# Reordering of the ScalarE token-major value copy across HGRN2 heads, and rescheduling of VectorE modulation sums in the attention and output phases

A Trainium2 kernel in raw Bass, reviewed for correctness before it was run.

## The reference

~~~python
import math
import jax, jax.numpy as jnp
from jax import lax
import numpy as np
D_MODEL = 1024
BATCH = 1
SEQ = 512
DEPTH = 1
HG_HEADS = 4
HG_KDIM = 128
HG_VDIM = 128
HG_WIDTH = HG_HEADS * HG_VDIM
HG_FDIM = HG_HEADS * HG_KDIM
HG_CHUNK = 64
ATT_HEADS = 4
ATT_HEAD_DIM = 128
ATT_WIDTH = ATT_HEADS * ATT_HEAD_DIM
IDX_HEADS = 8
IDX_DIM = 64
INDEX_TOPK_MAX = 256
QUERY_BLOCK = 128
D_MIX = HG_WIDTH + ATT_WIDTH
ROPE_THETA = 500000.0
ROPE_FRACTION = 4
D_FF = -(-8 * D_MODEL // (3 * 256)) * 256
N_MOD = 6
EPS = 1e-6
IN_SIZES = (HG_FDIM, HG_FDIM, HG_WIDTH, HG_WIDTH,
            ATT_WIDTH, ATT_WIDTH, ATT_WIDTH,
            IDX_HEADS * IDX_DIM, IDX_DIM, IDX_HEADS)
D_IN = sum(IN_SIZES)
kernel_name = "hymba_hgrn2_dsa_block"
def rmsnorm(x, gain):
    xf = x.astype(jnp.float32)
    y = xf * lax.rsqrt(jnp.mean(xf * xf, axis=-1, keepdims=True) + EPS)
    return (y * gain.astype(jnp.float32)).astype(x.dtype)
def layernorm(x, w, b):
    xf = x.astype(jnp.float32)
    mu = jnp.mean(xf, axis=-1, keepdims=True)
    var = jnp.mean(jnp.square(xf - mu), axis=-1, keepdims=True)
    y = (xf - mu) * lax.rsqrt(var + EPS)
    return (y * w.astype(jnp.float32) + b.astype(jnp.float32)).astype(x.dtype)
def partial_rope(x, positions):
    d = x.shape[-1]
    rot = d // ROPE_FRACTION
    half = rot // 2
    inv_freq = ROPE_THETA ** (-jnp.arange(half, dtype=jnp.float32) / half)
    ang = positions.astype(jnp.float32)[..., None] * inv_freq
    cos = jnp.cos(ang)[:, :, None, :]
    sin = jnp.sin(ang)[:, :, None, :]
    xf = x.astype(jnp.float32)
    x1, x2, xp = xf[..., :half], xf[..., half:rot], xf[..., rot:]
    out = jnp.concatenate([x1 * cos - x2 * sin, x2 * cos + x1 * sin, xp], axis=-1)
    return out.astype(x.dtype)
def hgrn2_mixer(q, f_raw, i, g_out, lower_bound, out_norm):
    B, T, _ = q.shape
    nc = T // HG_CHUNK
    dt = q.dtype
    qf = jax.nn.silu(q.astype(jnp.float32)) * HG_KDIM ** -0.5
    f = lower_bound + (1.0 - lower_bound) * jax.nn.sigmoid(f_raw.astype(jnp.float32))
    k = 1.0 - f
    logf = jnp.log(f)
    def chunks(a, d):
        return a.reshape(B, nc, HG_CHUNK, HG_HEADS, d).transpose(1, 0, 3, 2, 4)
    qc, kc = chunks(qf, HG_KDIM), chunks(k, HG_KDIM)
    gc = jnp.cumsum(chunks(logf, HG_KDIM), axis=3)
    vc = chunks(i.astype(jnp.float32), HG_VDIM)
    causal = jnp.tril(jnp.ones((HG_CHUNK, HG_CHUNK), dtype=bool))
    def step(S, inp):
        qb, kb, vb, gb = inp
        o_inter = jnp.einsum('bhtk,bhkv->bhtv', qb * jnp.exp(gb), S)
        diff = gb[:, :, :, None, :] - gb[:, :, None, :, :]
        decay = jnp.exp(jnp.where(causal[None, None, :, :, None], diff, -jnp.inf))
        A = jnp.einsum('bhtk,bhsk,bhtsk->bhts', qb, kb, decay)
        o_intra = jnp.einsum('bhts,bhsv->bhtv', A, vb)
        g_last = gb[:, :, -1]
        S_new = jnp.exp(g_last)[..., None] * S + jnp.einsum(
            'bhsk,bhsv->bhkv', kb * jnp.exp(g_last[:, :, None, :] - gb), vb)
        return S_new, o_inter + o_intra
    S0 = jnp.zeros((B, HG_HEADS, HG_KDIM, HG_VDIM), jnp.float32)
    _, o = lax.scan(step, S0, (qc, kc, vc, gc))
    o = o.transpose(1, 0, 3, 2, 4).reshape(B, T, HG_HEADS, HG_VDIM)
    o = o * lax.rsqrt(jnp.mean(o * o, axis=-1, keepdims=True) + EPS)
    o = o * out_norm.astype(jnp.float32).reshape(HG_HEADS, HG_VDIM)
    o = o.reshape(B, T, HG_WIDTH) * jax.nn.silu(g_out.astype(jnp.float32))
    return o.astype(dt)
def dsa_mixer(q, k, v, q_idx, k_idx, w_idx, positions, k_norm_w, k_norm_b):
    B, T, _ = q.shape
    topk = min(INDEX_TOPK_MAX, T // 4)
    nb = T // QUERY_BLOCK
    q = partial_rope(q.reshape(B, T, ATT_HEADS, ATT_HEAD_DIM), positions)
    k = partial_rope(k.reshape(B, T, ATT_HEADS, ATT_HEAD_DIM), positions)
    v = v.reshape(B, T, ATT_HEADS, ATT_HEAD_DIM)
    q_idx = partial_rope(q_idx.reshape(B, T, IDX_HEADS, IDX_DIM), positions)
    k_idx = layernorm(k_idx, k_norm_w, k_norm_b)
    k_idx = partial_rope(k_idx[:, :, None, :], positions)[:, :, 0, :]
    w_idx = w_idx * (IDX_HEADS ** -0.5 * IDX_DIM ** -0.5)
    key_pos = jnp.arange(T, dtype=jnp.int32)
    gather = jax.vmap(lambda a, ix: a[ix])
    scale = ATT_HEAD_DIM ** -0.5
    def to_blocks(a):
        return a.reshape(B, nb, QUERY_BLOCK, *a.shape[2:]).swapaxes(0, 1)
    def block(args):
        qi, wi, qb, tq = args
        s = jnp.einsum('bqhd,bsd->bqhs', qi, k_idx)
        score = jnp.einsum('bqh,bqhs->bqs', wi, jax.nn.relu(s)).astype(jnp.float32)
        score = jnp.where(key_pos[None, None, :] <= tq[None, :, None], score, -jnp.inf)
        _, idx = lax.top_k(score, topk)
        valid = idx <= tq[None, :, None]
        ks = gather(k, idx)
        vs = gather(v, idx)
        logits = jnp.einsum('bqhd,bqkhd->bhqk', qb, ks).astype(jnp.float32) * scale
        logits = jnp.where(valid[:, None], logits, -jnp.inf)
        p = jax.nn.softmax(logits, axis=-1).astype(vs.dtype)
        return jnp.einsum('bhqk,bqkhd->bqhd', p, vs)
    o = lax.map(block, (to_blocks(q_idx), to_blocks(w_idx), to_blocks(q),
                        key_pos.reshape(nb, QUERY_BLOCK)))
    return o.swapaxes(0, 1).reshape(B, T, ATT_WIDTH)
def setup_inputs(seed: int = 0) -> dict:
    key = jax.random.key(seed)
    ks = jax.random.split(key, 20)
    nrm = lambda k, shape, s: jax.random.normal(k, shape, jnp.float32) * s
    gain = lambda k, shape: 1.0 + 0.02 * jax.random.normal(k, shape, jnp.float32)
    x = nrm(ks[0], (BATCH, SEQ, D_MODEL), 1.0)
    c = nrm(ks[1], (BATCH, D_MODEL), 1.0)
    positions = (jnp.arange(SEQ, dtype=jnp.int32)[None, :]
                 + jax.random.randint(ks[2], (BATCH, 1), 0, 4096, dtype=jnp.int32))
    return {
        "x": x,
        "c": c,
        "positions": positions,
        "w_ada": nrm(ks[3], (DEPTH, D_MODEL, N_MOD * D_MODEL), 0.5 * D_MODEL ** -0.5),
        "b_ada": nrm(ks[4], (DEPTH, N_MOD * D_MODEL), 0.01),
        "norm_pre_mix": gain(ks[5], (DEPTH, D_MODEL)),
        "norm_post_mix": gain(ks[6], (DEPTH, D_MODEL)),
        "norm_pre_ffn": gain(ks[7], (DEPTH, D_MODEL)),
        "norm_post_ffn": gain(ks[8], (DEPTH, D_MODEL)),
        "w_in": nrm(ks[9], (DEPTH, D_MODEL, D_IN), D_MODEL ** -0.5),
        "hgrn_lower_bound": nrm(ks[10], (DEPTH + 1, HG_FDIM), 1.0),
        "hgrn_out_norm": gain(ks[11], (DEPTH, HG_WIDTH)),
        "idx_k_norm_w": gain(ks[12], (DEPTH, IDX_DIM)),
        "idx_k_norm_b": nrm(ks[13], (DEPTH, IDX_DIM), 0.02),
        "w_out": nrm(ks[14], (DEPTH, D_MIX, D_MODEL), D_MIX ** -0.5),
        "w_ffn_in": nrm(ks[15], (DEPTH, D_MODEL, 2 * D_FF), D_MODEL ** -0.5),
        "w_ffn_out": nrm(ks[16], (DEPTH, D_FF, D_MODEL), D_FF ** -0.5),
    }
def reference(x, c, positions, w_ada, b_ada, norm_pre_mix, norm_post_mix, norm_pre_ffn,
              norm_post_ffn, w_in, hgrn_lower_bound, hgrn_out_norm, idx_k_norm_w, idx_k_norm_b,
              w_out, w_ffn_in, w_ffn_out):
    split_points = np.cumsum(IN_SIZES)[:-1].tolist()
    lb_all = jnp.cumsum(jax.nn.softmax(hgrn_lower_bound.astype(jnp.float32), axis=0), axis=0)
    for layer in range(DEPTH):
        mod = jax.nn.silu(c) @ w_ada[layer] + b_ada[layer]
        sh_m, sc_m, gt_m, sh_f, sc_f, gt_f = [m[:, None, :] for m in jnp.split(mod, N_MOD, axis=-1)]
        h = rmsnorm(x, norm_pre_mix[layer]) * (1.0 + sc_m) + sh_m
        proj = h @ w_in[layer]
        (hq, hf, hi, hg, aq, ak, av, iq, ik, iw) = jnp.split(proj, split_points, axis=-1)
        o_hg = hgrn2_mixer(hq, hf, hi, hg, lb_all[layer], hgrn_out_norm[layer])
        o_att = dsa_mixer(aq, ak, av, iq, ik, iw, positions,
                          idx_k_norm_w[layer], idx_k_norm_b[layer])
        y = jnp.concatenate([o_hg, o_att], axis=-1) @ w_out[layer]
        x = x + gt_m * rmsnorm(y, norm_post_mix[layer])
        h = rmsnorm(x, norm_pre_ffn[layer]) * (1.0 + sc_f) + sh_f
        gate, up = jnp.split(h @ w_ffn_in[layer], 2, axis=-1)
        y = (jax.nn.silu(gate) * up) @ w_ffn_out[layer]
        x = x + gt_f * rmsnorm(y, norm_post_ffn[layer])
    return x
_drawn_inputs = setup_inputs
def setup_inputs(seed=0):
    import zlib
    import numpy as np
    out = dict(_drawn_inputs(seed))
    spreads = {}
    factors = {'b_ada': 3.092,
     'norm_pre_mix': 4.832,
     'norm_post_mix': 8.0,
     'norm_pre_ffn': 22.583,
     'norm_post_ffn': 35.699,
     'hgrn_out_norm': 8.0,
     'idx_k_norm_w': 8.0,
     'idx_k_norm_b': 8.0}
    for name, (base, spread) in spreads.items():
        noise = np.random.default_rng([zlib.crc32(name.encode()), seed]).standard_normal(out[name].shape)
        drawn = base * np.exp(spread * noise) if base else spread * noise
        out[name] = __import__('jax').numpy.asarray(drawn.astype(out[name].dtype))
    for name, factor in factors.items():
        out[name] = (out[name] * factor).astype(out[name].dtype)
    return out
~~~

## The kernel before

This version passed the check below.

Parts that the change does not touch are left out, as marked.

~~~python
from contextlib import ExitStack
import numpy as np
import concourse.bass as bass
from concourse import mybir
P = 128
D_MODEL = 1024
SEQ = 512
HG_HEADS = 4
ATT_HEADS = 4
HEAD = 128
IDX_HEADS = 8
IDX_DIM = 64
TOPK = min(256, SEQ // 4)
D_FF = -(-8 * D_MODEL // (3 * 256)) * 256
ROPE_THETA = 500000.0
EPS = 1e-6
KT = D_MODEL // P
TT = SEQ // P
FT = D_FF // P
COL_Q, COL_F, COL_I, COL_G = 0, 512, 1024, 1536
COL_AQ, COL_AK, COL_AV, COL_IQ, COL_IK = 2048, 2560, 3072, 3584, 4096
IK_COLS = IDX_DIM + IDX_HEADS
D_IN = COL_IK + IK_COLS
G_HG, G_ATT, G_OUT, G_FIN = 8, 24, 36, 44
PAIRS, FIRST_PAIR = FT // 2, 2
PLAIN = 2 * FIRST_PAIR
G_WIN = G_FIN + 2 * PLAIN
G_FOUT = G_WIN + 4 * (FT - PLAIN)
QUADS = (FT - 2) // 4
FOUT_OPS = ((1, 0), (1, 1), (1, 2), (5, 0), (1, 3), (5, 1), (1, 4), (5, 2), (6, 0), (5, 3), (6, 1), (5, 4), (6, 2),
            (4, 0), (6, 3), (4, 1), (6, 4), (4, 2), (2, 0), (4, 3), (2, 1), (4, 4), (3, 0), (3, 1), (3, 2), (3, 3),
            (7, 0), (3, 4), (7, 1), (7, 2), (7, 3), (7, 4), (2, 2), (2, 3), (2, 4))
FOUT_AT = {op: n for n, op in enumerate(FOUT_OPS)}
N_OPS = len(FOUT_OPS)
N_GROUPS = G_FOUT + N_OPS + 2
FOUT_BANKS = {1: (6, 7), 2: (6, 7), 5: (4, 5), 7: (4, 5), 6: (0, 1), 3: (0, 1), 4: (2, 3)}
OUT_BANKS = (6, 0, 7, 1, 2, 4, 3, 5)
ACT_PART = {1: 0, 3: 0, 6: 1, 7: 1, 2: 2, 4: 3}
ADD_TO = {1: (0, 1), 5: (1, 1), 6: (1, 0), 3: (0, 1)}
CHAIN = {1: 5, 5: 6, 6: 4, 3: 7}
LOAD_OF = {1: (0, 0), 2: (1, 0), 3: (1, 1)}
RAW_USES = (((1, 0), (5, 0), (6, 0), (4, 0), (3, 2), (7, 2)), ((1, 1), (5, 1), (6, 1), (4, 1), (3, 3), (7, 3)),
# ... lines 43 to 45 left out
RAW_OF = {use: raw for raw, uses in enumerate(RAW_USES) for use in uses}
ADDS = [op for op in FOUT_OPS if op[0] in CHAIN]
ADDED_AS = {(CHAIN[kind], q): n for n, (kind, q) in enumerate(ADDS)}
LOADED_AS = {use: 1 + n for uses in RAW_USES for n, use in enumerate(u for u in uses if u not in ADDED_AS)}
SUMS_AHEAD = {1: 0, 3: 1, 5: 2, 7: 3, 9: 4}
LAST_SUMS_AHEAD = {11: 0, 13: 1, 14: 2, 15: 3, 17: 4}
U_HG, U_ATT, U_OUT, U_FIN, U_FOUT = (2, 2, 2, 2), (6, 6, 6), (10, 10, 10, 6), (12, 12, 12, 8), (23, 23, 23, 19)
ADA_COLS = 512
START_ADA = KT
START_TILES = ((0,), (1,), (2, 3), (4, 5), (6, 7))
START_USED = (1, 2, 4, 6, 8)
SUM_LOADS, SUMS = 12, 24
IDX_COLS = IDX_HEADS * IDX_DIM + IK_COLS
IDX_ORDER = (4, 0, 1, 2, 3)
SCORE_ORDER = [(t, h + 4 * half + 2 * (n > 2)) for half in range(2)
               for n, t in enumerate((1, 2, 3, 1, 2, 3)) for h in range(2)]
SUM_AT = (0, 2, 1, 3)
HALF = SEQ // 2
QUART = KT * P // 2
LEVELS = 10
RUN_STEPS = (0, 7, 16, 23, 29, 31)
LAST_STEPS = (0, 7, 12, 16, 20, 23)
RUN_ROUNDS = ((0,), (1, 2, 3), (4, 5), (6, 7, 8), (9, 10, 11))
FIRST_ROUNDS = ((0, 1), (2, 3, 4), (5, 6, 7), (8, 9, 10), (11, 12, 13))
LAST_ROUNDS = ((0,), (1, 2), (3,), (4, 5, 6), (7, 8))
PARTNER_HEAD = [(r + 16) % 32 for r in range(32)]
PARTNER_IDX = [(r + 8) % 16 if r < 16 else r for r in range(32)]
ROUNDS = TOPK // 8
NEG = -1e30
TAKEN = -3e38
C_BADA, C_PRE_MIX, C_PRE_FFN, C_ONORM, C_LB = 0, 48, 56, 64, 68
N_PRM = 76
def tile_count(i, v, each, more):
    return i * (2 * each) + (each * (v - PLAIN) + more)
def build(nc, x, c, positions, w_ada, b_ada, norm_post_mix, norm_post_ffn, w_in, w_out, w_ffn_in, w_ffn_out, small_rows,
          small_cols, out):
    f32, f32r, u32, i32 = mybir.dt.float32, mybir.dt.float32r, mybir.dt.uint32, mybir.dt.int32
    ALU, ACT = mybir.AluOpType, mybir.ActivationFunctionType
    ds = bass.ds
    ctx = ExitStack()
    with ctx:
        def sb(name, cols, dt=f32, parts=P):
            return ctx.enter_context(nc.sbuf_tensor(name, [parts, cols], dt))
        def sem(name):
            return ctx.enter_context(nc.semaphore(name))
# ... lines 91 to 212 left out
        ps = [ctx.enter_context(nc.psum_tensor(f"ps{b}", [P, SEQ], f32)) for b in range(8)]
# ... lines 214 to 270 left out
        def _(sp):
# ... lines 272 to 422 left out
            def load_fout(use):
                raw = RAW_OF[use]
                if isinstance(use, int):
                    sp.dma_start(out_raw[raw], w_ffn_out[0][use * P:(use + 1) * P, :]).then_inc(raw_loaded[raw], 16)
                else:
# ... lines 428 to 448 left out
        def _(pool):
# ... lines 450 to 490 left out
            def weight_sums(i, v, last_two):
                gate_w, up_w = w_raw[2 * v], w_raw[2 * v + 1]
                if isinstance(i, int) and v == 0:
                    if not last_two:
                        pool.wait_ge(xs_ok, KT)
# ... lines 496 to 521 left out
        def _(sc):
# ... lines 523 to 625 left out
                              ACT.Copy).then_inc(idx_raw, 1)
            copy_idx(0)
            copy_idx(1)
            copy_idx(2)
            sc.wait_ge(ik_mm, 1)
            sc.activation(relu[0], ps[7][:, :], ACT.Square).then_inc(ik_act, 1)
            copy_idx(3)
            copy_idx(4)
            sc.wait_ge(wt_mm, 1)
            sc.activation(w_tok[:, :], ps[4][:, 0:IDX_HEADS * TT], ACT.Copy,
                          scale=float(IDX_HEADS ** -0.5 * IDX_DIM ** -0.5)).then_inc(wt_ok, 1)
            sc.wait_ge(ik_mm, 2)
            sc.activation(relu[1], ps[6][:, :], ACT.Ln, scale=1.0 / IDX_DIM, bias=eps[:, :]).then_inc(ik_act, 1)
            sc.wait_ge(ik_act, 2)
            sc.activation(relu[1], relu[1], ACT.Exp, scale=-0.5).then_inc(ik_act, 1)
            split_hi(2, U_HG[2], G_HG - 1)
            split_hi(3, U_HG[3], G_HG)
            def hg_f(hh):
                sc.wait_ge(group_done, hh * 4 + (G_HG + 1))
                if not (isinstance(hh, int) and hh == 0):
                    sc.wait_ge(lvl_mm, hh * LEVELS + (2 - LEVELS))
                sc.activation(f_, ps[1][:, :], ACT.Sigmoid).then_inc(f_sig, 1)
            def hg_q(hh):
                sc.wait_ge(group_done, hh * 4 + (G_HG + 2))
                sc.activation(q_silu, ps[0][:, :], ACT.Silu).then_inc(q_ok, 1)
            def hg_i(hh):
                sc.wait_ge(group_done, hh * 4 + (G_HG + 3))
                sc.activation(i_t, ps[1][:, :], ACT.Copy).then_inc(i_raw, 1)
                split_hi(0, hh + (U_HG[0] + 1), hh * 4 + (G_HG + 1))
            def hg_g(hh):
                sc.wait_ge(group_done, hh * 4 + (G_HG + 4))
                sc.activation(mix[:, ds(hh * SEQ, SEQ)], ps[0][:, :], ACT.Silu).then_inc(g_ok, 1)
            def hg_next_hi(hh):
                split_hi(1, hh + (U_HG[1] + 1), hh * 4 + (G_HG + 2))
            def level_32(h):
                sc.wait_ge(lvl_mm, h * LEVELS + 7)
                pv = ps[2][:, 0:P].rearrange("p (c t) -> p c t", c=TT)
                sc.activation(at_diag[0:32, :, 32:64], pv[0:32, :, :], ACT.Copy)
                sc.activation(at_diag[64:96, :, 96:128], pv[64:96, :, :], ACT.Copy).then_inc(outer_out, 1)
                sc.wait_ge(lvl_out, h * 6 + 6)
                bv = blk.rearrange("p (c t) -> p c t", c=TT)
                for j in range(4):
                    rows = slice(32 * j, 32 * j + 32)
                    last_copy = sc.activation(at_diag[rows, :, rows], bv[rows, :, :], ACT.Copy)
                last_copy.then_inc(blk_out, 1)
            def level_64(h):
                sc.wait_ge(lvl_mm, h * LEVELS + 8)
                pv = ps[3][:, 0:2 * P].rearrange("p (c t) -> p c t", c=TT)
                sc.activation(at_diag[0:64, :, 64:128], pv[0:64, :, :], ACT.Copy).then_inc(outer_out, 1)
            def outer_levels(h):
                sc.wait_ge(lvl_mm, h * LEVELS + 9)
                sc.activation(att_hg[:, P:2 * P], ps[2][:, 0:P], ACT.Copy)
                sc.activation(att_hg[:, 2 * SEQ + 3 * P:3 * SEQ], ps[2][:, P:2 * P], ACT.Copy).then_inc(outer_out, 1)
                sc.wait_ge(lvl_mm, h * LEVELS + 10)
                sc.activation(att_hg[:, 0:2 * SEQ].rearrange("p (c t) -> p c t", c=2)[:, :, 2 * P:4 * P],
                              ps[3][:, :].rearrange("p (c t) -> p c t", c=2), ACT.Copy).then_inc(outer_out, 1)
            def att_raw(h, js=(0, 1, 2)):
                for j, dst in ((j, (aq, ak, av)[j]) for j in js):
                    sc.wait_ge(group_done, h * 3 + (G_ATT + j + 1))
                    sc.activation(dst, ps[(1, 0, 1)[j]][:, :], ACT.Copy).then_inc(a_raw, 1)
                    if j == 0:
                        split_hi(2, h + U_ATT[2], h * 3 + G_ATT)
                    else:
                        split_hi(j - 1, h + (U_ATT[j - 1] + 1), h * 3 + (G_ATT + j))
            def keep(h, st):
                sc.wait_ge(lvl_ready, h * LEVELS + (st + 1))
                for at, (now, ahead) in enumerate(zip(level_tiles(st), level_tiles(st + 1))):
                    last_copy = sc.activation(level_halves(ahead, 1 << (st - 1))[:, :, at, :],
                                              level_halves(now, 1 << (st - 1))[:, :, at, :], ACT.Copy)
                last_copy.then_inc(lvl_kept, 1)
            def hg_body(h, last):
                sc.wait_ge(iv_mm, h + 1)
                sc.activation(i_tok, ps[6][:, :], ACT.Copy).then_inc(iv_ok, 1)
                keep(h, 2)
                if not last:
                    nc.scalar.preload_act_table_set("sigmoid_and_others")
                if last:
                    keep(h, 4)
                    att_raw(0, (0,))
                    keep(h, 6)
                    att_raw(0, (1,))
                    level_32(h)
                else:
                    split_hi(2, h + 1 + U_HG[2], h * 4 + (G_HG + 3))
                    keep(h, 4)
                    hg_f(h + 1)
                    hg_q(h + 1)
                    keep(h, 6)
                    split_hi(3, h + 1 + U_HG[3], h * 4 + (G_HG + 4))
                    level_32(h)
                    hg_i(h + 1)
                level_64(h)
                outer_levels(h)
                sc.wait_ge(o_mm, h + 1)
                sc.activation(o_sq, ps[7][:, :], ACT.Square).then_inc(osq_ok, 1)
                if last:
                    att_raw(0, (2,))
                else:
                    sc.wait_ge(osq_ok, h * 2 + 1)
                    sc.activation(o_hi, o_sq, ACT.Copy).then_inc(osq_ok, 1)
                    hg_g(h + 1)
                nc.scalar.preload_act_table_set("natural_log_exp_and_others")
                if not last:
                    hg_next_hi(h + 1)
                sc.wait_ge(oss_mm, h + 1)
                sc.activation(o_rstd, ps[4][:, :], ACT.Ln, scale=1.0 / HEAD, bias=eps[:, :]).then_inc(oln_ok, 1)
                sc.wait_ge(oln_ok, h + 1)
                sc.activation(o_rstd, o_rstd, ACT.Exp, scale=-0.5).then_inc(ors_ok, 1)
            sc.activation(hg_par[:, :].rearrange("p (h n) -> p h n", n=3)[:, :, 1], lb_diff[:, :],
                          ACT.Sigmoid).then_inc(lb_ok, 1)
            def relu_four(first):
                for at in range(first, first + 4):
                    n = first + SUM_AT[at % 4]
                    t = SCORE_ORDER[n][0]
                    sc.wait_ge(sc_mm, n + 1)
                    if first:
                        sc.wait_ge(sc_acc, at - 3)
                    sc.activation(relu[n % 4][:, 0:P * (t + 1)], ps[2 + n % 4][:, 0:P * (t + 1)],
                                  ACT.Relu).then_inc(sc_relu, 1)
            hg_f(0)
            relu_four(0)
            sines(0)
            relu_four(4)
            hg_q(0)
            sc.wait_ge(small, 1)
            sc.wait_ge(f_sig, 1)
            sc.activation(f_w, f_, ACT.Identity, scale=hg_par[:, 0:1], bias=hg_par[:, 1:2]).then_inc(f_ok, 1)
            for first in range(8, 24, 4):
                relu_four(first)
                if first == 8:
                    sc.wait_ge(f_ok, 1)
                    sc.activation(k_b, f_w, ACT.Copy, scale=float(-HEAD ** -0.5),
                                  bias=float(HEAD ** -0.5)).then_inc(lvl_ready, 1)
            hg_i(0)
            sc.activation(ones_r[:, :], ones[:, :], ACT.Copy).then_inc(gate_hi_ok, 1)
            hg_g(0)
            hg_next_hi(0)
            sc.wait_ge(gate_zero, 2)
            with sc.Fori(0, HG_HEADS - 1) as h:
                hg_body(h, False)
            hg_body(HG_HEADS - 1, True)
            def split_x_hi(k):
                tile_k = slice(k * SEQ, (k + 1) * SEQ)
                sc.activation(h_hi[:, tile_k], mix[:, tile_k], ACT.Copy).then_inc(xs_hi, 1)
            def att_body(h, last):
                if last:
                    for k in range(4):
                        split_x_hi(k)
                        if k in (1, 2):
                            split_hi(1 + k, U_OUT[1 + k], G_OUT)
                sc.wait_ge(v_mm, h + 1)
                sc.activation(av_tok, ps[6][:, :], ACT.Copy).then_inc(v_ok, 1)
                def put_pt(t):
                    sc.wait_ge(pt_mm, h * 4 + (t + 1))
                    sc.activation(pt.rearrange("p (s t) -> p s t", s=TT)[:, 0:t + 1, t * P:(t + 1) * P],
                                  ps[7 - t % 2 if last else 4 + t % 2][:, 0:P * (t + 1)].rearrange(
                                      "p (s t) -> p s t", s=t + 1),
                                  ACT.Copy).then_inc(pt_ok, 1)
                for t in range(TT):
                    sc.wait_ge(nm_ok, h * 4 + (t + 1))
                    sc.activation(probs[t], probs[t], ACT.Exp, bias=nmx[:, t:t + 1], scale=float(HEAD ** -0.5),
                                  accum_out=rs[:, t:t + 1]).then_inc(exp_ok, 1)
                    if t == 1 and not last:
                        att_raw(h + 1, (0,))
                    if t >= 2:
                        put_pt(t - 2)
                    if last and t == 2:
                        sc.wait_ge(sum_used, KT)
                        sc.activation(first_hi[:, :], sum_gate_mix, ACT.Copy).then_inc(gate_hi_ok, 1)
                if not last:
                    att_raw(h + 1, (1,))
                put_pt(2)
                put_pt(3)
                if not last:
                    att_raw(h + 1, (2,))
# ... lines 801 to 883 left out
            def win_tile(i, v, next_hi):
                bank = 4 - 4 * v
                first = isinstance(i, int) and i == FIRST_PAIR and v == 0
                def snap(out, b):
                    sc.activation(out, ps[bank + b][:, 0:HALF], ACT.Copy).then_inc(snap_ok, 1)
# ... lines 889 to 981 left out
        def _(ve):
            V = nc.vector
# ... lines 984 to 1038 left out
            def clip_angles(kind):
# ... lines 1040 to 1045 left out
                astep(V.tensor_scalar(a, a, 3.1415925, -3.1415925, ALU.min, ALU.max))
            def add_sum(i):
                ve.wait_ge(sum_loaded[i // 2 % 2], 16 * (i // 4 + 1))
                w = sum_slot[i // 2 % 2][:, i % 2 * D_MODEL:(i % 2 + 1) * D_MODEL]
# ... lines 1050 to 1224 left out
            def head_tail(h):
# ... lines 1226 to 1228 left out
                ve.wait_ge(on_ok, h + 1)
                ve.wait_ge(hp_ok, h * 2 + (2 if isinstance(h, int) and h == HG_HEADS - 1 else 3))
                ve.wait_ge(g_ok, h + 1)
                V.scalar_tensor_tensor(out=mix[:, ds(h * SEQ, SEQ)], in0=o_n, scalar=hp_out[:, :],
                                       in1=mix[:, ds(h * SEQ, SEQ)], op0=ALU.mult, op1=ALU.mult).then_inc(hg_out, 1)
                ve.wait_ge(hg_out, h + 1)
            def prepare(h, first=False):
# ... lines 1236 to 1247 left out
                V.tensor_tensor(q_f, q_silu, f_w, ALU.mult).then_inc(lvl_ready, 1)
            def hg_body(h):
                ahead = 0 if isinstance(h, int) and h == 0 else 2
                run_rounds = RUN_ROUNDS
                if isinstance(h, int):
                    run_rounds = {0: FIRST_ROUNDS, HG_HEADS - 1: LAST_ROUNDS}[h]
                def find_eight(n):
                    t = (n + ahead) % 3 + 1
                    if not (isinstance(h, int) and h == 0 and n < 3):
                        wait_apart(top_rep, h * 12 + (n + ahead - 2))
                    V.max(top8[:, 8 * (t - 1):8 * t], sc_t[t]).then_inc(top_max, 1)
                def take_eight(n):
                    t = (n + ahead) % 3 + 1
                    wait_apart(top_max, h * 12 + (n + ahead + 1))
                    V.match_replace(out=sc_t[t], in_to_replace=top8[:, 8 * (t - 1):8 * t], in_values=sc_t[t],
                                    imm_value=TAKEN).then_inc(top_rep, 1)
                if isinstance(h, int) and h == 0:
                    prepare(0, True)
                    split_lo(G_HG + 4, 0)
# ... lines 1267 to 1290 left out
                def take_block(st):
# ... lines 1292 to 1294 left out
                    if st == 0:
                        if not (isinstance(h, int) and h == 0):
                            ve.wait_ge(blk_out, h)
                        V.tensor_tensor(bv, pv, m.to_broadcast([P, TT, 32]), ALU.mult).then_inc(lvl_out, 1)
                    else:
                        wait_apart(lvl_out, h * 6 + st)
                        V.copy_predicated(bv, m.bitcast(u32).to_broadcast([P, TT, 32]), pv).then_inc(lvl_out, 1)
                def next_low(run):
                    if isinstance(h, int) and h == HG_HEADS - 1:
                        if run in (0, 2, 4):
                            split_lo(*{0: (G_ATT + 1, 1), 2: (G_ATT + 2, 2), 4: (G_ATT + 3, 0)}[run])
                    elif run < 4:
                        split_lo(h * 4 + (G_HG + 5 + run), (run + 1) % 4)
                for run, rounds in enumerate(run_rounds):
                    if run == 0:
                        ve.wait_ge(lvl_mm, h * LEVELS + 1)
                        for n in rounds:
                            find_eight(n)
                        take_block(0)
                        for n in rounds:
                            take_eight(n)
                        ve.wait_ge(lvl_mm, h * LEVELS + 2)
                        advance(1)
                        advance(2)
                        take_block(1)
                        if not (isinstance(h, int) and h == 0):
                            head_tail(h - 1)
                        next_low(0)
                        continue
                    if run < 4:
                        ve.wait_ge(lvl_mm, h * LEVELS + (2 * run + 2))
                        advance(2 * run + 1)
                        advance(2 * run + 2)
                    elif not (isinstance(h, int) and h == HG_HEADS - 1):
                        ve.wait_ge(lvl_mm, h * LEVELS + LEVELS)
                        prepare(h + 1)
                    low_first = run == 2 and isinstance(h, int) and h == HG_HEADS - 1
                    if low_first:
                        take_block(2 * run)
                        take_block(2 * run + 1)
                        next_low(run)
                    for n in rounds:
                        find_eight(n)
                    if run < 3 and not low_first:
                        take_block(2 * run)
                        take_block(2 * run + 1)
                    if run == 1:
                        next_low(1)
                    for n in rounds:
                        take_eight(n)
                    if run == 4 and isinstance(h, int) and h == HG_HEADS - 1:
                        ve.wait_ge(lvl_mm, h * LEVELS + LEVELS)
                    if run > 1 and not low_first:
                        next_low(run)
                if isinstance(h, int) and h == HG_HEADS - 1:
                    ve.wait_ge(sin_ok, 4)
                    att_rotate(0)
                    find_eight(9)
                    take_eight(9)
            def att_rotate(h):
                rot = slice(0, 32)
                both, swapped, turned = (t.rearrange("p (two s) -> p two s", two=2) for t in (qk[rot, :], qk_swap[rot, :], qk_cos[rot, :]))
                cos, sin = (t[rot, None, :].to_broadcast([32, 2, SEQ]) for t in (cos_h, sin_h))
                wait_apart(a_raw, h * 3 + 2)
                V.stream_shuffle(qk_swap[rot, :], qk[rot, :], PARTNER_HEAD).then_inc(a_swap, 1)
                V.tensor_tensor(turned, both, cos, ALU.mult)
                ve.wait_ge(a_swap, h + 1)
                V.tensor_tensor(swapped, swapped, sin, ALU.mult).then_inc(a_t, 1)
                ve.wait_ge(a_t, h + 1)
                V.tensor_tensor(both, turned, swapped, ALU.add).then_inc(a_rope, 2)
            hg_body(0)
            with ve.Fori(1, HG_HEADS - 1) as h:
                hg_body(h)
            hg_body(HG_HEADS - 1)
            def att_body(h, first, last):
                sums = ((0, 1, 2), range(3, 8), range(8, 13), (13, 14))[h]
                if first:
                    ve.wait_ge(top_rep, HG_HEADS * 12)
                def normalise(t):
                    ve.wait_ge(exp_ok, h * 4 + (t + 1))
                    V.reciprocal(ri[:, t:t + 1], rs[:, t:t + 1]).then_inc(ri_ok, 1)
                    ve.wait_ge(ri_ok, h * 4 + (t + 1))
                    V.tensor_scalar(probs[t], probs[t], ri[:, t:t + 1], None, ALU.mult).then_inc(p_ok, 1)
                for t in range(TT):
                    if first and t:
                        V.tensor_scalar(bias_t[t], sc_t[t], TAKEN / 2, NEG, ALU.is_gt, ALU.mult).then_inc(bias_ok, 1)
                        ve.wait_ge(bias_ok, t)
                    ve.wait_ge(lg_mm, h * 4 + (t + 1))
                    V.tensor_tensor_reduce(out=probs[t], in0=ps[(4 if last else 2) + t % 2][:, 0:P * (t + 1)],
                                           in1=bias_t[t], scale=1.0, scalar=TAKEN, op0=ALU.add, op1=ALU.max,
                                           accum_out=mx[:, t:t + 1]).then_inc(lg_ok, 1)
                    ve.wait_ge(lg_ok, h * 4 + (t + 1))
                    V.tensor_scalar(nmx[:, t:t + 1], mx[:, t:t + 1], float(-HEAD ** -0.5), None,
                                    ALU.mult).then_inc(nm_ok, 1)
                    if t:
                        normalise(t - 1)
                    if not last and t == 1:
                        split_lo(h * 3 + (G_ATT + 4), 1)
                    if last and t < 3:
                        split_x_lo(t + 1)
                        split_lo(G_OUT + 1 + t, 1 + t)
                    if not last and t == 2:
                        add_sum(sums[0])
                        add_sum(sums[1])
                        split_lo(h * 3 + (G_ATT + 5), 2)
                normalise(TT - 1)
                if first:
                    head_tail(HG_HEADS - 1)
                if not last:
                    for i in sums[2:]:
                        add_sum(i)
                    split_lo(h * 3 + (G_ATT + 6), 0)
                    att_rotate(h + 1)
                if h == ATT_HEADS - 2:
                    split_x_lo(0)
                if last:
                    ve.wait_ge(gate_hi_ok, 2)
                    V.tensor_tensor(first_lo[:, :], sum_gate_mix, first_hi[:, :].bitcast(f32),
                                    ALU.subtract).then_inc(gate_lo_ok, 1)
                    add_sum(sums[0])
                    add_sum(sums[1])
                    ve.wait_ge(post_loaded, 16)
                    for b in range(2):
                        ve.wait_ge(gate_mm, b + 1)
                        V.tensor_tensor(gate_mix[:, b * SEQ:(b + 1) * SEQ], ps[(5, 7)[b]][:, :],
                                        gate_mix[:, b * SEQ:(b + 1) * SEQ], ALU.mult).then_inc(gate_ok, 1)
                ve.wait_ge(pv_mm, h * 4 + 4)
                V.tensor_copy(mix[:, (HG_HEADS + h) * SEQ:(HG_HEADS + h + 1) * SEQ],
                              ps[4 if last else 7][:, :]).then_inc(att_out, 1)
            for h in range(ATT_HEADS):
                att_body(h, h == 0, h == ATT_HEADS - 1)
            def gate_rows(seen, t, gate, halves=(0, 1)):
                for b in (2 * t + half for half in halves):
                    n = 8 * seen + b
                    ve.wait_ge(ysq_ok, n + 1)
                    if n >= 2:
                        ve.wait_ge(res_ok, n - 1)
                    V.tensor_tensor(y_tmp[b % 2], ps[OUT_BANKS[b] if seen else b][:, :], gate[:, (b % 2) * SEQ:(b % 2 + 1) * SEQ],
                                    ALU.mult).then_inc(yt_ok, 1)
            def add_rows(seen, t):
                ve.wait_ge(yrs_ok, TT * seen + t + 1)
                for b in (2 * t, 2 * t + 1):
                    ve.wait_ge(yt_ok, 8 * seen + b + 1)
                    V.scalar_tensor_tensor(out=xr[:, b * SEQ:(b + 1) * SEQ], in0=y_tmp[b % 2],
                                           scalar=rstd[:, 4 + t:5 + t], in1=xr[:, b * SEQ:(b + 1) * SEQ],
                                           op0=ALU.mult, op1=ALU.add).then_inc(res_ok, 1)
            for k in range(4, KT - 1):
                split_x_lo(k)
            for k in range(4, KT):
                add_sum(11 + k)
                split_lo(G_OUT + k, k % 4)
                if k == 4:
                    split_x_lo(KT - 1)
            add_sum(19)
            add_sum(20)
            add_sum(21)
            ve.wait_ge(x_loaded[0], 16 * TT + 16)
            ve.wait_ge(gate_ok, 2)
            for t in range(TT - 1):
                gate_rows(0, t, gate_mix)
                add_rows(0, t)
                if t:
                    norm_rows(1, t - 1)
                if t < 2:
                    add_sum(22 + t)
                if t == 1:
                    split_first_lo()
            gate_rows(0, TT - 1, gate_mix, (0,))
            split_second_lo()
            norm_rows(1, TT - 2)
            gate_rows(0, TT - 1, gate_mix, (1,))
            add_rows(0, TT - 1)
            ve.wait_ge(res_ok, 2 * TT)
            last_half = xr[:, (2 * TT - 1) * SEQ:2 * TT * SEQ]
            V.tensor_tensor_reduce(out=junk_rows[:, SEQ:2 * SEQ], in0=last_half, in1=last_half, scale=1.0 / D_MODEL,
                                   scalar=EPS, op0=ALU.mult, op1=ALU.add, accum_out=ss_last[:, :]).then_inc(ss_half, 1)
            ve.wait_ge(ada_sum, 1)
            V.tensor_tensor(mod[:, 24:40].rearrange("p (s q) -> p s q", s=4),
                            ps[3][:, 0:16].rearrange("p (q s) -> p s q", s=4),
                            prm[:, 24:40].rearrange("p (s q) -> p s q", s=4), ALU.add).then_inc(mod_ok, 1)
            ve.wait_ge(mod_ok, 1)
            V.scalar_tensor_tensor(out=scale_ffn[:, :], in0=mod[:, 32:40], scalar=1.0,
                                   in1=prm[:, C_PRE_FFN:C_PRE_FFN + KT], op0=ALU.add,
                                   op1=ALU.mult).then_inc(scale_ok, 1)
            split_second_rest(2)
            norm_last_rows()
            ve.wait_ge(scale_ok, 1)
            norm_features(24, scale_ffn)
            def plain_swiglu(i, v):
                ve.wait_ge(silu_done[v], i + 1)
                ve.wait_ge(group_done, G_FIN + 4 * i + 2 * v + 2)
                tile = part(act, (2 * i + v) * SEQ)
                V.tensor_tensor(tile, tile, ps[2 * v + 1][:, :], ALU.mult).then_inc(act_ok[v], 1)
            def feature_sum_lo(n):
                ve.wait_ge(ht_hi_ok, n + 1)
                if n == 3:
                    hi, lo, src = (t.rearrange("p (k s) -> p k s", k=4) for t in (
                        h_hi[:, 0:4 * SEQ], h_lo[:, 0:4 * SEQ], ht_32[3]))
                    hi, lo = hi[:, :, HALF:SEQ], lo[:, :, HALF:SEQ]
                else:
                    hi, lo, src = (*(part(t, ht_place[n], 4 * HALF) for t in (ht_hi, ht_lo)), ht_32[n])
                V.tensor_tensor(lo, src, hi.bitcast(f32), ALU.subtract).then_inc(ht_lo_ok, 1)
            def win_lo(i, v, u):
                ve.wait_ge(hi_ok, tile_count(i, v, 4, G_WIN + 1 + u))
                src = win_source(v, u)
                n = src.shape[1]
                V.tensor_tensor(w_lo[u][:, 0:n], src, w_hi[u][:, 0:n].bitcast(f32), ALU.subtract).then_inc(lo_ok, 1)
            def fout_lo(n):
                ve.wait_ge(hi_ok, G_FOUT + n + 1)
                V.tensor_tensor(w_lo[n % 4][:, :], out_raw[RAW_OF[fout_use(n)]], w_hi[n % 4][:, :].bitcast(f32),
                                ALU.subtract).then_inc(lo_ok, 1)
            def fout_act_lo(n):
                ve.wait_ge(xs_hi, KT + n + 1)
                hi, lo = (by_pair(part(t, n % 4 * SEQ)) for t in (ht_hi, ht_lo))
                V.tensor_tensor(lo, fout_features(n), hi.bitcast(f32), ALU.subtract).then_inc(xs_ok, 1)
            def first_sums(q):
                a = quad_parts(q)
                s1 = by_pair(s1_place[q % 2])
                V.tensor_tensor(s1, a[:, :, 3, :], a[:, :, 1, :], ALU.subtract).then_inc(ht_32_ok, 1)
                ve.wait_ge(ht_32_ok, 4 + 2 * q + 1)
                V.tensor_tensor(a[:, :, 1, :], s1, a[:, :, 0, :], ALU.add).then_inc(ht_32_ok, 1)
            def last_sums(q):
                a = quad_parts(q)
                ve.wait_ge(xs_ok, KT + FOUT_AT[6, q] + 1)
# ... lines 1519 to 1655 left out
        def _(te):
# ... lines 1657 to 1817 left out
            for unit in (2, 3, 4):
                k, first = START_TILES[unit][0] - 1, 4 * int(unit == 2)
                idx_high(k, IDX_ORDER[:first])
                start_ada(unit)
# ... lines 1822 to 1829 left out
            def hg_project(hh, start, end):
                for j, k in ((s // KT, s % KT) for s in range(start, end)):
                    if k == 0:
                        te.wait_ge(lo_ok, hh * 4 + (G_HG + j + 1))
                        if j >= 2:
                            te.wait_ge((f_sig, q_ok)[j - 2], hh + 1)
                        elif isinstance(hh, int) and hh == 0:
                            te.wait_ge(idx_raw, 3 - j)
                        else:
                            te.wait_ge((i_raw, g_ok)[j], hh)
                    feature_step(k, j, 1 - j % 2)
            def att_project(h, start, end):
                for j, k in ((s // KT, s % KT) for s in range(start, end)):
                    if k == 0:
                        te.wait_ge(lo_ok, h * 3 + (G_ATT + j + 1))
                        if isinstance(h, int) and h == 0:
                            te.wait_ge((i_raw, g_ok, a_raw)[j], (HG_HEADS, HG_HEADS, 1)[j])
                        elif j != 1:
# ... lines 1848 to 1890 left out
            te.wait_ge(sc_relu, 24)
            def hg_body(h, last_head):
                def level(st):
                    te.wait_ge(lvl_ready, h * LEVELS + (st + 1))
# ... lines 1895 to 1932 left out
                def project(run):
                    start, end = (LAST_STEPS if last_head else RUN_STEPS)[run:run + 2]
                    if run == 0 and not (isinstance(h, int) and h == 0):
                        steps(start, start + 2)
                        te.wait_ge(o_split, h + 32)
# ... lines 1938 to 1964 left out
                else:
                    hg_project(h + 1, 31, 32)
            hg_body(0, False)
            with te.Fori(1, HG_HEADS - 1) as h:
                hg_body(h, False)
            hg_body(HG_HEADS - 1, True)
            def logits(h, t, bank):
                if t >= 2:
# ... lines 1973 to 2229 left out
_INS = ["x", "c", "positions", "w_ada", "b_ada", "norm_pre_mix", "norm_post_mix", "norm_pre_ffn", "norm_post_ffn",
# ... lines 2231 to 2242 left out
def kernel(**inputs):
# ... lines 2244 to 2254 left out
    for name, a in given.items():
        arrays[f"in_{name}"] = a
        args.append(nc.dram_tensor(f"in_{name}", a.shape, mybir.dt.from_np(a.dtype), kind="ExternalInput").ap())
    out = nc.dram_tensor("out_0", (1, SEQ, D_MODEL), mybir.dt.float32, kind="ExternalOutput").ap()
# ... lines 2259 to 2262 left out
~~~

## The change

The change moves ScalarE's copy of the transposed values (`ps[6]` to `i_tok`) for head h+1 to the tail of head h, in the slack before `oss_mm`. The next head's body can then start directly with its level copies. Head 0 gets its own copy at its start, and the sigmoid table preload moves ahead of the body's first copies. On VectorE a few `add_sum` calls shift between the last attention heads and the output-projection loop to balance the load, with their order 0 to 23 kept.

~~~diff
--- before.py
+++ after.py
@@ -692,14 +692,17 @@
                 for at, (now, ahead) in enumerate(zip(level_tiles(st), level_tiles(st + 1))):
                     last_copy = sc.activation(level_halves(ahead, 1 << (st - 1))[:, :, at, :],
                                               level_halves(now, 1 << (st - 1))[:, :, at, :], ACT.Copy)
                 last_copy.then_inc(lvl_kept, 1)
-            def hg_body(h, last):
+            def keep_i(h):
                 sc.wait_ge(iv_mm, h + 1)
                 sc.activation(i_tok, ps[6][:, :], ACT.Copy).then_inc(iv_ok, 1)
-                keep(h, 2)
+            def hg_body(h, last):
                 if not last:
                     nc.scalar.preload_act_table_set("sigmoid_and_others")
+                if isinstance(h, int) and h == 0:
+                    keep_i(0)
+                keep(h, 2)
                 if last:
                     keep(h, 4)
                     att_raw(0, (0,))
                     keep(h, 6)
@@ -726,8 +729,9 @@
                     hg_g(h + 1)
                 nc.scalar.preload_act_table_set("natural_log_exp_and_others")
                 if not last:
                     hg_next_hi(h + 1)
+                    keep_i(h + 1)
                 sc.wait_ge(oss_mm, h + 1)
                 sc.activation(o_rstd, ps[4][:, :], ACT.Ln, scale=1.0 / HEAD, bias=eps[:, :]).then_inc(oln_ok, 1)
                 sc.wait_ge(oln_ok, h + 1)
                 sc.activation(o_rstd, o_rstd, ACT.Exp, scale=-0.5).then_inc(ors_ok, 1)
@@ -1366,9 +1370,9 @@
             with ve.Fori(1, HG_HEADS - 1) as h:
                 hg_body(h)
             hg_body(HG_HEADS - 1)
             def att_body(h, first, last):
-                sums = ((0, 1, 2), range(3, 8), range(8, 13), (13, 14))[h]
+                sums = ((0, 1, 2), range(3, 8), range(8, 12), (12, 13, 14))[h]
                 if first:
                     ve.wait_ge(top_rep, HG_HEADS * 12)
                 def normalise(t):
                     ve.wait_ge(exp_ok, h * 4 + (t + 1))
@@ -1417,8 +1421,9 @@
                     for b in range(2):
                         ve.wait_ge(gate_mm, b + 1)
                         V.tensor_tensor(gate_mix[:, b * SEQ:(b + 1) * SEQ], ps[(5, 7)[b]][:, :],
                                         gate_mix[:, b * SEQ:(b + 1) * SEQ], ALU.mult).then_inc(gate_ok, 1)
+                    add_sum(sums[2])
                 ve.wait_ge(pv_mm, h * 4 + 4)
                 V.tensor_copy(mix[:, (HG_HEADS + h) * SEQ:(HG_HEADS + h + 1) * SEQ],
                               ps[4 if last else 7][:, :]).then_inc(att_out, 1)
             for h in range(ATT_HEADS):
@@ -1440,13 +1445,14 @@
                                            op0=ALU.mult, op1=ALU.add).then_inc(res_ok, 1)
             for k in range(4, KT - 1):
                 split_x_lo(k)
             for k in range(4, KT):
-                add_sum(11 + k)
+                if k == 4:
+                    add_sum(15)
+                add_sum(12 + k)
                 split_lo(G_OUT + k, k % 4)
                 if k == 4:
                     split_x_lo(KT - 1)
-            add_sum(19)
             add_sum(20)
             add_sum(21)
             ve.wait_ge(x_loaded[0], 16 * TT + 16)
             ve.wait_ge(gate_ok, 2)
~~~

## The check

The check is the build for the chip, then a run in the instruction-level simulator with its race detector on. The run must end, and the outputs must be finite and agree with the reference within bounds. The ways it can end:

A. it passes
B. a data race: two accesses to the same memory (SBUF, PSUM or DRAM) that nothing orders, a PSUM bank conflict among them
C. a semaphore race: a wait that different increments can meet, or an increment or clear that is not ordered with a wait and can change what the wait sees
D. deadlock or hang: instructions wait on each other for ever, whether the build finds the cycle, the simulator stops, or the run times out
E. NaN or inf turns up in an output or on the way
F. wrong values: finite, but they differ from the reference by more than the check allows
G. a read of memory that was never written or still holds another tile's data, or an access out of bounds
H. the build refuses the kernel: no space, an operand or instruction that the hardware rules do not allow, or a check of the builder such as low-precision accumulation
I. the chip stops the program with an error

## The review, before the run

**`i_tok`, `iv_mm`, `iv_ok` (most at risk).** The old body ran `sc.wait_ge(iv_mm, h + 1)`, the copy and `.then_inc(iv_ok, 1)` once per head, so four times for h = 0 to 3. The new code splits this in two:
- `keep_i(h + 1)` under `if not last`, near the end of the body.
- `keep_i(0)` under `if isinstance(h, int) and h == 0`, near the start.

What matters is how ScalarE calls the body. The unchanged lines are `with sc.Fori(0, HG_HEADS - 1) as h: hg_body(h, False)` and then `hg_body(HG_HEADS - 1, True)`. Head 0 is therefore the first trip of a runtime loop, where `h` is a loop value and not a Python int. The only int ever passed is 3.

VectorE and TensorE differ. They peel head 0 with `hg_body(0)` or `hg_body(0, False)` and loop from 1, so the same `isinstance` idiom works there. On ScalarE the guard is false at both traces, and `keep_i(0)` is never emitted.

Counts:
- The loop emits `keep_i(h + 1)` for h = 0, 1, 2, so `iv_ok` reaches at most 3 where it used to reach 4.
- In trip 0 ScalarE reaches `sc.wait_ge(o_mm, h + 1)`, that is `o_mm >= 1`, before any `keep_i`.
- The output matmul of head 0 needs `i_tok`, and `iv_ok` is the signal that it is ready. The TensorE wait is in an omitted part, but this semaphore has no other evident purpose, and the earlier version passed the race detector.
- TensorE therefore waits for `iv_ok >= 1`, while ScalarE waits for `o_mm >= 1`. The first `iv_ok` increment lies behind that wait, so neither proceeds.

If the omitted wait instead guards only the reuse of `ps[6]`, then `iv_mm` of head 1 waits on `iv_ok >= 1` while `keep_i(1)` waits on `iv_mm >= 2`. That is also a cycle. A wait for the fourth count could never be met either. Only a kernel with no `iv_ok` wait at head 0 would go on to read `i_tok` without head 0's copy, which is unlikely.

**`i_tok` reuse for later heads.** The early copy for h+1 follows `sc.wait_ge(o_mm, h + 1)` in the same body. Head h's output matmul has finished with `i_tok` by then, so the overwrite is ordered.

**`iv_mm` before `oss_mm`.** ScalarE now waits for head h+1's transpose before it makes `ors_ok` of head h. TensorE must issue that transpose without needing `ors_ok(h)`. VectorE's `prepare(h + 1)` runs in run 4 of head h, and `head_tail(h)` comes only after the first two levels of h+1. This looks feasible, but the transpose's exact place is omitted.

**Activation tables.** Only the place of `preload_act_table_set("sigmoid_and_others")` moves. The copies after either preload are `ACT.Copy`, which the Trainium skill's "ScalarE: Activation LUTs" page lists among the functions present in every set. Safe.

**`add_sum` order.** The sequence is:
- head 0: 0 to 2
- head 1: 3 to 7
- head 2: 8 to 11
- last head: 12, 13, then 14 after the gates
- k = 4: 15 and 16
- k = 5 to 7: 17, 18, 19
- then 20, 21, and 22, 23 in the row loop

Each is called once, in order, and `sums[2]` exists in the last head.

**Sum slots.** Load n holds sums 2n and 2n+1, with two slots alternating. Load 8 (16, 17) needs 12 and 13 used, and both are used in the last head. Load 9 needs 14 and 15, which precede 18. `add_sum(16)` now runs before `split_lo(G_OUT + 4, 0)`. That relies on the load queue's order, which is omitted, so it is a small residual doubt.

**Shapes, dtypes, numerics.** The operands and arithmetic are unchanged.

**Least trusted place:** `if isinstance(h, int) and h == 0: keep_i(0)` inside a body that ScalarE enters for head 0 through `sc.Fori(0, ...)`.

Chances: A 2%, B 2%, C 1%, D 92%, E 0.5%, F 0.5%, G 1.5%, H 0.4%, I 0.1%.

Forecast: D

## The result

The version deadlocked.

~~~text
DeadlockException: Deadlock detected!
simulate(): machine quiescent with 8 timeline(s) still parked — deadlock:
  core 0 I-159: parked on SemWait { wait: SyncWait { sync_type: semaphore, id: 149, ant_name: Some("lo_ok"), wait_mode: sem_ge_reg, wait_value: None, wait_reg: Some("SP_tmp_156") }, receive_overhead_ns: 0 }
  core 0 I-2350: parked on SemWait { wait: SyncWait { sync_type: semaphore, id: 199, ant_name: Some("osq_ok"), wait_mode: sem_ge_reg, wait_value: None, wait_reg: Some("DVE_tmp_2347") }, receive_overhead_ns: 7 }
  core 0 I-4456: parked on SemWait { wait: SyncWait { sync_type: semaphore, id: 189, ant_name: Some("iv_ok"), wait_mode: sem_ge_imm, wait_value: Some(1), wait_reg: None }, receive_overhead_ns: 12 }
  core 0 I-511: parked on SemWait { wait: SyncWait { sync_type: semaphore, id: 220, ant_name: Some("att_out"), wait_mode: sem_ge_imm, wait_value: Some(4), wait_reg: None }, receive_overhead_ns: 35 }
  core 0 I-513: parked on DeviceAcquire { device: Engine { engine: Pool, component: WAIT_STAGE }, role: OTHER, parts: DeviceParts { mask: 65535, mode: 0 } }
  core 0 I-7034: parked on DeviceAcquire { device: Engine { engine: Activation, component: WAIT_STAGE }, role: OTHER, parts: DeviceParts { mask: 65535, mode: 0 } }
  core 0 I-7050: parked on DeviceAcquire { device: Engine { engine: DVE, component: WAIT_STAGE }, role: OTHER, parts: DeviceParts { mask: 65535, mode: 0 } }
  core 0 I-957: parked on SemWait { wait: SyncWait { sync_type: semaphore, id: 198, ant_name: Some("o_mm"), wait_mode: sem_ge_reg, wait_value: None, wait_reg: Some("Activation_tmp_891") }, receive_overhead_ns: 8 }
  Core 0: ACT waits for PE, PE waits for ACT.
  The program has branches, so an instruction said to be still to come may never run.
  Core 0: ACT is stuck at I-957 (Activation, kernel.py:723): o_mm (Sem198) is 0 and must be >= 1. PE I-4461 (Matmult, kernel.py:1964) would add 1, but comes 5 instructions after I-4456, where PE is stuck; 2 more instructions would add to it.
  Core 0: PE is stuck at I-4456 (EventSemaphore, just before kernel.py:1964): iv_ok (Sem189) is 0 and must be >= 1. ACT I-981 (Activation, kernel.py:698) would add 1, but comes 10 instructions after I-957, where ACT is stuck.
  Core 0: PL is stuck at I-511 (Memset, kernel.py:490): att_out (Sem220) is 0 and must be >= 4. DVE I-2825 (TensorCopy, kernel.py:1427) would add 1, but comes 279 instructions after I-2350, where DVE is stuck; 3 more instructions would add to it.
[cut]
~~~

## The repair

A later version passed the same check. Against the failing version:

~~~diff
--- before.py
+++ after.py
@@ -693,20 +693,18 @@
                     last_copy = sc.activation(level_halves(ahead, 1 << (st - 1))[:, :, at, :],
                                               level_halves(now, 1 << (st - 1))[:, :, at, :], ACT.Copy)
                 last_copy.then_inc(lvl_kept, 1)
             def keep_i(h):
                 sc.wait_ge(iv_mm, h + 1)
                 sc.activation(i_tok, ps[6][:, :], ACT.Copy).then_inc(iv_ok, 1)
             def hg_body(h, last):
                 if not last:
                     nc.scalar.preload_act_table_set("sigmoid_and_others")
-                if isinstance(h, int) and h == 0:
-                    keep_i(0)
                 keep(h, 2)
                 if last:
                     keep(h, 4)
                     att_raw(0, (0,))
                     keep(h, 6)
                     att_raw(0, (1,))
                     level_32(h)
                 else:
                     split_hi(2, h + 1 + U_HG[2], h * 4 + (G_HG + 3))
@@ -759,18 +757,19 @@
                 if first == 8:
                     sc.wait_ge(f_ok, 1)
                     sc.activation(k_b, f_w, ACT.Copy, scale=float(-HEAD ** -0.5),
                                   bias=float(HEAD ** -0.5)).then_inc(lvl_ready, 1)
             hg_i(0)
             sc.activation(ones_r[:, :], ones[:, :], ACT.Copy).then_inc(gate_hi_ok, 1)
             hg_g(0)
             hg_next_hi(0)
             sc.wait_ge(gate_zero, 2)
+            keep_i(0)
             with sc.Fori(0, HG_HEADS - 1) as h:
                 hg_body(h, False)
             hg_body(HG_HEADS - 1, True)
             def split_x_hi(k):
                 tile_k = slice(k * SEQ, (k + 1) * SEQ)
                 sc.activation(h_hi[:, tile_k], mix[:, tile_k], ACT.Copy).then_inc(xs_hi, 1)
             def att_body(h, last):
                 if last:
                     for k in range(4):
~~~

## Which parts matter

Each of these was run through the same check:

- only the part of the repair at lines 702 to 703 (from `if isinstance(h, int) and h == 0:`) of the failing version: deadlocked, as before
- only the part of the repair at lines 768 to 768 (from `with sc.Fori(0, HG_HEADS - 1) as h:`) of the failing version: passed the check

## Why

The fault is the pair of lines `if isinstance(h, int) and h == 0:` and `keep_i(0)`, placed inside ScalarE's `hg_body`. ScalarE enters that body for head 0 through `with sc.Fori(0, HG_HEADS - 1) as h: hg_body(h, False)`. There `h` is a runtime loop value, so the `isinstance` test is false. The only Python int that ScalarE passes is `HG_HEADS - 1`, which is 3, so `h == 0` is false there too. `keep_i(0)` is never emitted.

VectorE and TensorE peel head 0, with `hg_body(0)` and `hg_body(0, False)`, and start their loops at 1. The same guard holds in VectorE's peeled head-0 body and fails on ScalarE.

Before the change, the copy `sc.activation(i_tok, ps[6][:, :], ACT.Copy).then_inc(iv_ok, 1)` opened every ScalarE head body, so `iv_ok` counted 4. After the change, the only emitted copy is `keep_i(h + 1)` under `if not last`, near the end of the body. The trips h = 0, 1, 2 give at most 3 increments, and none of them is for head 0.

The deadlock, in code order on each engine:

- **ScalarE.** It stops at I-957 (`kernel.py:723`, the `o_sq` Square), where `o_mm` is 0 and must be at least 1. The wait is `sc.wait_ge(o_mm, h + 1)`, so a value of 1 means h = 0, the first trip. The next instruction that would raise `iv_ok`, I-981 (`kernel.py:698`, the copy in `keep_i`), comes 10 instructions later.
- **TensorE.** It stops at I-4456, where `iv_ok` is 0 and must be at least 1. The next instruction that would raise `o_mm`, I-4461 (`kernel.py:1964`), comes 5 instructions later.

Each engine is therefore parked ahead of the increment the other needs. The tool states it as "ACT waits for PE, PE waits for ACT." In that trip I-981 is `keep_i(1)`, so even that increment would have announced head 1's values, not head 0's.

The message places Pool's `att_out` wait behind VectorE, which is parked on `osq_ok`. ScalarE raises `osq_ok` in the Square at line 723 and in the copy after it, so VectorE and Pool are downstream of the cycle. SyncE's parked `lo_ok` wait also fits that, though its exact chain lies in code that is left out.

The repair adds `keep_i(0)` just before `with sc.Fori(0, HG_HEADS - 1) as h:`. This issues head 0's copy once, ahead of the `o_mm >= 1` wait. On ScalarE that is the place it had before the change, where it opened the first trip. `iv_ok` again counts 1 + 3 = 4. This is a cure: the missing producer is back.

The part runs decide which line matters. The insertion alone passed, and removing the guarded pair alone deadlocked as before. The removed pair is code that never emits anything, so its removal is only tidying.

The earlier table preload, `keep_i(h + 1)` at the tail of the body, and the moved `add_sum` calls all stay in the passing version. None of them had to be undone; moving the copy to the tail is what made a separate copy for head 0 necessary.

## On a chip

The fault would hang the chip as well: ScalarE and TensorE would each wait on a semaphore whose next increment lies behind the other's wait. This rests on the code and on the Trainium skill's "Debugging Trainium Hangs" page, which lists unsatisfiable semaphore waits among the causes of kernel-level hangs; no chip run is shown.

## The review in hindsight

The review was right. The deciding step was to ask how each engine calls its body rather than to read the guard alone: "Head 0 is therefore the first trip of a runtime loop, where `h` is a loop value and not a Python int. The only int ever passed is 3." It contrasted this with the peeled head 0 on VectorE and TensorE.

It then put `sc.wait_ge(o_mm, h + 1)` before the first `keep_i` in the first trip and predicted that TensorE would wait for `iv_ok >= 1`. The tool reported exactly that pair, with those values. The TensorE wait was in omitted code. The review marked it as inferred and worked through the alternatives, and the run settled it in favour of its main reading.

Its two residual doubts, the placing of `iv_mm` against `oss_mm` and the order of the sum loads, were closed by the passing repair, which keeps both moves.

## What to carry to other kernels

A Python test such as `isinstance(h, int) and h == 0` is decided when the body is traced. Before relying on it, check for each engine whether that iteration is peeled or is the first trip of a runtime loop, because engines in one kernel can differ. When a step moves from the start of one iteration to the end of the previous one, the first iteration needs a prologue: count the increments again over all trips and check that the first one comes before any wait that depends on it. Here the prologue belonged just before the loop, and that one line alone made the check pass.
